# A change to a kernel

A Trainium2 kernel in Tile for eight cores. Each change is traced through the code before it is run; then its result is given, and at the end why.

## The inputs

From the reference program:

~~~python
D_MODEL = 1024
BATCH = 1
SEQ = 1024
DEPTH = 1
N_MIXERS = 3
CHUNK = 64
Q_BLOCK = 128
RMS_EPS = 1e-6
LN_EPS = 1e-5
CONV_WIDTH = D_MODEL
CONV_K = 31
FOX_HEAD_DIM = 64
FOX_HEADS = D_MODEL // FOX_HEAD_DIM
FOX_WIDTH = FOX_HEADS * FOX_HEAD_DIM
SSM_WIDTH = D_MODEL
SSM_GROUP = 16
SSM_GROUPS = SSM_WIDTH // SSM_GROUP
SSM_STATE = 64
DT_MIN = 1e-3
DT_MAX = 1e-1
N_CONV_LAYERS = len(range(0, DEPTH, N_MIXERS))
N_FOX_LAYERS = len(range(1, DEPTH, N_MIXERS))
N_SSM_LAYERS = len(range(2, DEPTH, N_MIXERS))
kernel_name = "interleaved_conv_fox_s5_trunk"
~~~

The reference program's inputs, by name, type and shape, before any split over the cores:

~~~text
x: bfloat16 [1, 1024, 1024]
norm_g: bfloat16 [1, 1024]
a_w_in: bfloat16 [1, 1024, 3072]
a_conv_w: bfloat16 [1, 31, 1024]
a_conv_b: bfloat16 [1, 1024]
a_ln_g: bfloat16 [1, 1024]
a_ln_b: bfloat16 [1, 1024]
a_w_out: bfloat16 [1, 1024, 1024]
b_w_in: bfloat16 [0, 1024, 4112]
b_f_bias: bfloat16 [0, 16]
b_q_norm: bfloat16 [0, 64]
b_k_norm: bfloat16 [0, 64]
b_w_out: bfloat16 [0, 1024, 1024]
c_w_in: bfloat16 [0, 1024, 2048]
c_log_dt: bfloat16 [0, 64]
c_a_re: bfloat16 [0, 64, 64]
c_a_im: bfloat16 [0, 64, 64]
c_b_re: bfloat16 [0, 64, 64, 16]
c_b_im: bfloat16 [0, 64, 64, 16]
c_c_re: bfloat16 [0, 64, 16, 64]
c_c_im: bfloat16 [0, 64, 16, 64]
c_d: bfloat16 [0, 1024]
c_w_glu: bfloat16 [0, 1024, 1024]
c_b_glu: bfloat16 [0, 1024]
c_w_out: bfloat16 [0, 1024, 1024]
~~~

## The kernel

This version passes the check below.

~~~python
from contextlib import ExitStack
import numpy as np
import ml_dtypes
import concourse.bass as bass
from concourse import mybir
from concourse.masks import make_identity
from concourse.libnrt import PhysicalAddress, logical_to_physical_core_id, get_dma_mask_from_physical
BF = mybir.dt.bfloat16
F32 = mybir.dt.float32
ACTF = mybir.ActivationFunctionType
ALU = mybir.AluOpType
ET = mybir.EngineType
SYNC_CLASS = mybir.DependencyClass.Sync
SYNC_REASON = mybir.DependencyReason.DATA
GROUP = [list(range(8))]
AXES = ("core_a", "core_b", "hbm")
D = 1024
KT = 8
TAPS = 31
PIECES = ((0,), (1,), (2,), (3,), (4,), (5,), (6,), (7,))
ND = 5
NT = 4 * TAPS
DEPTH = 6
QUARTERS = (0, 2, 1, 3)
PARTS = (64, 32, 32)
RMS_EPS = 1e-6
LN_EPS = 1e-5
def input_shard_spec():
    return {
        "a_conv_w": (None, None, AXES),
        "a_conv_b": (None, AXES),
    }
def const_table():
    sel = np.zeros((128, 2, 8 * ND), np.float32)
    for g in range(4):
        for tap in range(TAPS):
            for half in range(2):
                j = 30 - tap + g + 4 * half
                if j < 8 * ND:
                    sel[g * TAPS + tap, half, j] = 0.5
    chan = np.zeros((128, 16), np.float32)
    chan[np.arange(128), np.arange(128) % 16] = 1.0
    grp = np.zeros((128, 4), np.float32)
    for g in range(4):
        grp[g * TAPS:(g + 1) * TAPS, g] = 1.0
    rep = np.zeros((128, 128), np.float32)
    for g in range(4):
        rep[np.arange(TAPS), g * TAPS + np.arange(TAPS)] = 1.0
    pad = np.zeros((128, 256 - 148 - 16 * ND), np.float32)
    return np.concatenate([sel.reshape(128, -1), chan, grp, rep, pad], axis=1).astype(ml_dtypes.bfloat16)
def peers(arm):
    node = arm.node_id_4
    me = arm.logical % 8
    base = arm.logical - me
    src = logical_to_physical_core_id(arm.logical, node)
    res = []
    for r in range(8):
        d = logical_to_physical_core_id(base + r, node)
        res.append((PhysicalAddress.from_phys(d, node_id=node), get_dma_mask_from_physical(src, d)))
    return me, res
def near_far(res):
    near = [r for r in range(1, 8) if res[r][1] == 0xffff]
    return near, [r for r in range(1, 8) if r not in near]
def runs(ranks):
    spans = []
    for r in ranks:
        if spans and spans[-1][1] == r:
            spans[-1][1] = r + 1
        else:
            spans.append([r, r + 1])
    return spans
def kernel(tc, ins, outs):
    nc = tc.nc
    out = outs[0][0].rearrange("(s h) k -> s h k", h=8)
    x = ins["x"][0].rearrange("(s h) k -> h s k", h=8)
    w_in = ins["a_w_in"][0].rearrange("(kt k) n -> k kt n", k=128)
    w_out2 = ins["a_w_out"][0].rearrange("(b p h) n -> h p b n", p=128, h=2)
    w_out4 = ins["a_w_out"][0].rearrange("(b p h) n -> h p b n", p=128, h=4)
    PSUM = bass.MemoryType.PSUM
    ctab = nc.inline_tensor(const_table(), name="ctab")
    V, S, P, T = nc.vector, nc.scalar, nc.gpsimd, nc.tensor
    sync = nc.sync
    with ExitStack() as stack:
        p = stack.enter_context(tc.tile_pool(name="s", bufs=1))
        ps = stack.enter_context(tc.tile_pool(name="ps", bufs=1, space=PSUM))
        stack.enter_context(tc.manual_schedule(engines={ET.PE, ET.Activation, ET.DVE, ET.SP, ET.Pool}))
        def bank(i, name, shape, dt=F32):
            return ps.tile(shape, dt, tag=f"b{i}", name=name)
        def sb(name, shape, dt=BF):
            return p.tile(shape, dt, name=name)
        xo = sb("xo", [128, D])
        wab = [sb(f"wab{i}", [128, n, 2, 128]) for i, n in enumerate((4, 2, 2))]
        ws = [sb(f"ws{kt}", [128, 4, 2, 32]) for kt in range(KT)]
        wg = [sb(f"wg{i}", [128, D]) for i in range(KT)]
        wo = sb("wo", [128, 8, D])
        ct = sb("ct", [128, 256])
        par = sb("par", [8, 128])
        cw = sb("cw", [TAPS, 128])
        cbias = sb("cbias", [128, 128])
        lnb = sb("lnb", [128, D])
        lng = sb("lng", [128, D])
        V.memset(lnb[:], 0.0)
        identf = sb("identf", [128, 128], F32)
        make_identity(nc, identf[:])
        ident = sb("ident", [128, 128])
        V.tensor_copy(ident[:], identf[:])
        ident = ident[:]
        for arm in tc.SwitchCoreId([ET.SP], n=128):
            me = arm.logical % 8
            for i in range(2):
                sync.dma_start(out=xo[:, 512 * i:512 * i + 512], in_=x[me, :, 512 * i:512 * i + 512])
            for i, (k0, k1) in enumerate(((0, 4), (4, 6), (6, 8))):
                for a in range(2):
                    if (i, a) == (0, 1):
                        sync.dma_start(out=par[:], in_=ins["norm_g"][0].rearrange("(r c) -> r c", r=8))
                    sync.dma_start(out=wab[i][:, :, a, :], in_=w_in[:, k0:k1, a * D + me * 128:a * D + me * 128 + 128])
                if i == 0:
                    sync.dma_start(out=ct[:], in_=ctab[:, :])
                    sync.dma_start(out=cbias[:], in_=ins["a_conv_b"][0:1, :].broadcast_to([128, 128]))
        sync.dma_start(out=lnb[0:1, :], in_=ins["a_ln_b"][0:1, :])
        S.preload_act_table_set("silu_and_others")
        sel = ct[:, 0:16 * ND].rearrange("p (h j) -> p h j", h=2)
        chan = ct[:, 16 * ND:16 + 16 * ND]
        rep = ct[0:TAPS, 20 + 16 * ND:20 + 16 * ND + NT]
        hn = [sb(f"hn{i}", [128, 8, len(q), 128]) for i, q in enumerate(PIECES)]
        rall = sb("rall", [128, 8, 1], F32)
        recv = [sb(f"recv{i}", [128, 8, n]) for i, n in enumerate(PARTS)]
        G = sb("G", [128, 8, D])
        cc = stack.enter_context(tc.collective(replica_groups=GROUP, shared_outs=[t[:] for t in hn + recv + [rall, G]], sems=20))
        P.dma_start(out=cw[:], in_=ins["a_conv_w"][0])
        ones = sb("ones", [128, 128])
        V.memset(ones[:], 1.0)
        mhalf = sb("mhalf", [128, 1], F32)
        V.memset(mhalf[:], -0.5)
        uT = [sb(f"uT{o}", [128, 2, 132]) for o in range(4)]
        for o in range(4):
            V.memset(uT[o][:, :, 0:4], 0.0)
        bd = sb("bd", [128, KT, 12, 16])
        V.memset(bd[:, :, 0:4, :], 0.0)
        V.memset(bd[:, :, 8:12, :], 0.0)
        warm = bank(8, "warm", [128, 4, 128])
        def warm_up(n, dst=warm):
            for _ in range(n):
                T.matmul(dst[:, 0, :], lhsT=ident, rhs=ident, start=True, stop=True)
        warm_up(13)
        hnp = [sb(f"hno{i}", [128, n, 128]) for i, n in enumerate((1, 1, 2, 2, 2))]
        hno = [hnp[0][:, 0], hnp[1][:, 0]] + [hnp[kt // 2 + 1][:, kt % 2] for kt in range(2, 8)]
        xT = [bank(i + 1, f"xT{i}", [128, n, 128], BF) for i, n in enumerate((1, 1, 2, 2, 2))]
        for kt in range(KT):
            T.transpose(xT[kt if kt < 2 else kt // 2 + 1][:, 0 if kt < 2 else kt % 2, :], xo[:, kt * 128:(kt + 1) * 128], ident)
            if kt == 3:
                warm_up(1)
        for i in range(5):
            (V.tensor_copy if i % 2 else S.copy)(hnp[i][:], xT[i][:])
        def all_gather(i):
            inc = cc.remote_dma_broadcast_einops(
                hn[i][:].rearrange("k r t s -> k r (t s)"), hno[i],
                remote_sem=cc.sems[i], repeat="R P F -> S P R F")
            cc.wait_inc(cc.sems[i], inc, acquire=[hn[i][:]])
        for i in range(5):
            all_gather(i)
        parT = bank(6, "parT", [128, 8], BF)
        T.transpose(parT[:], par[:], ident[0:8, 0:8])
        prm = sb("prm", [128, 8], F32)
        V.tensor_copy(prm[:], parT[:])
        warm_up(7)
        ss = sb("ss", [128, 2], F32)
        sq = sb("sq", [128, D])
        V.scalar_tensor_tensor(out=sq[:, 512:], in0=xo[:, 512:], scalar=1.0 / D, in1=xo[:, 512:], op0=ALU.mult, op1=ALU.mult,
                               accum_out=ss[:, 1:2])
        def scale_w(kt):
            src = wab[max(kt // 2 - 1, 0)][:, kt if kt < 4 else kt % 2].rearrange("k a (j o) -> k o a j", o=4)
            if kt in (1, 3):
                V.tensor_scalar(out=ws[kt][:], in0=src, scalar1=prm[:, kt:kt + 1], scalar2=None, op0=ALU.mult)
            else:
                S.activation(out=ws[kt][:], in_=src, func=ACTF.Copy, scale=prm[:, kt:kt + 1])
        cwp = bank(7, "cwp", [128, 128])
        T.matmul(cwp[0:NT, :], lhsT=rep, rhs=cw[:], start=True, stop=True)
        cw4 = sb("cw4", [128, 128])
        for kt in range(2):
            scale_w(kt)
        S.copy(cw4[0:NT, :], cwp[0:NT, :])
        for kt in range(2, 4):
            scale_w(kt)
        grp = sb("grp", [128, 4], F32)
        V.tensor_copy(grp[:], ct[:, 16 + 16 * ND:20 + 16 * ND])
        for g in range(4):
            V.tensor_scalar(out=bd[0:NT, :, 4 + g, :].rearrange("p (o b) c -> p o b c", b=2),
                            in0=cw4[0:NT, :].rearrange("p (c b o) -> p o b c", b=2, o=4),
                            scalar1=grp[0:NT, g:g + 1], scalar2=None, op0=ALU.mult)
        S.activation(out=sq[:, 0:512], in_=xo[:, 0:512], func=ACTF.Square, scale=D ** -0.5, accum_out=ss[:, 0:1])
        rs = sb("rs", [128, 1], F32)
        V.tensor_scalar(out=rs[:], in0=ss[:, 0:1], scalar1=ss[:, 1:2], scalar2=RMS_EPS, op0=ALU.add, op1=ALU.add)
        rr = sb("rr", [128, 1], F32)
        P.tensor_tensor(out=rr[:], in0=rs[:], in1=mhalf[:], op=ALU.pow)
        z = [bank(1 + i, f"z{i}", [128, 8, 64]) for i in range(4)]
        def in_proj(i, os=range(4)):
            for t, kt in enumerate(PIECES[i]):
                for o in os:
                    for ph in range(8):
                        T.matmul(z[o][:, ph], lhsT=hn[i][:, ph, t, :], rhs=ws[kt][:, o].rearrange("k a j -> k (a j)"),
                                 start=(kt == 0 and ph == 0), stop=(kt == 7), skip_group_check=True)
        in_proj(0)
        inc = cc.remote_dma_broadcast_einops(rall[:].rearrange("p r o -> p r o"), rr[:], remote_sem=cc.sems[8], repeat="R P F -> S P R F")
        cc.wait_inc(cc.sems[8], inc, acquire=[rall[:]])
        rb = sb("rb", [128, 1])
        V.tensor_copy(rb[:], rr[:])
        for i in range(5, 8):
            all_gather(i)
        in_proj(1)
        tps = bank(5, "tps", [128, KT, 8 * ND])
        for b in range(KT):
            for half in range(2):
                T.matmul(tps[:, b, :], lhsT=bd[0:NT, b, 4 - 4 * half:12 - 4 * half].rearrange("p g c -> p (g c)"),
                         rhs=sel[0:NT, half, :], start=(b + half == 0), stop=(half == 1), skip_group_check=True)
        toep = sb("toep", [128, KT * ND, 8])
        V.tensor_copy(toep[:].rearrange("p a b -> p (a b)"), tps[:].rearrange("p a b -> p (a b)"))
        rqp = bank(6, "rqp", [128, 128])
        T.matmul(rqp[:], lhsT=rb[:].broadcast_to([128, 128]), rhs=ident, start=True, stop=True)
        rqb = sb("rqb", [128, 128])
        S.copy(rqb[:], rqp[:])
        hg = sb("hg", [128, KT, 128])
        def scale_own(kt):
            S.activation(out=hg[:, kt, :], in_=hno[kt], func=ACTF.Copy, scale=prm[:, kt:kt + 1])
        for kt in range(4):
            scale_own(kt)
        for kt in range(4, 8):
            scale_w(kt)
        for kt in range(4, 8):
            scale_own(kt)
        for i in range(2, 5):
            in_proj(i)
        W = [sb(f"W{o}", [128, 2 * ND, 16, 8]) for o in range(4)]
        gx = [sb(f"gx{i}", [128, 2, 128]) for i in range(4)]
        def build(eng, o):
            eng.tensor_tensor(out=W[o][:], in0=toep[:, 10 * o:10 * o + 10, None, :].broadcast_to([128, 10, 16, 8]),
                              in1=chan[:, None, :, None].broadcast_to([128, 10, 16, 8]), op=ALU.mult)
        def gate_rows(i):
            V.tensor_tensor(out=gx[i][:], in0=hg[:, 2 * i:2 * i + 2, :], in1=rqb[:, None, :].broadcast_to([128, 2, 128]), op=ALU.mult)
        build(V, 0)
        for t in [wg[i // 2][:, 512 * (i % 2):512 * (i % 2) + 1] for i in range(DEPTH)]:
            V.tensor_copy(t, W[0][:, 0, 0, 0:1])
        build(V, 2)
        build(P, 3)
        build(P, 1)
        for i in range(4):
            gate_rows(i)
        chain = []
        def load(**kw):
            i = sync.dma_start(**kw)
            if len(chain) >= DEPTH:
                tc.add_manual_dep(i.ins, chain[-DEPTH].ins.name, mybir.DependencyInfo(SYNC_CLASS, SYNC_REASON), reason="few loads in flight")
            chain.append(i)
        for i in range(KT):
            for h in range(2):
                load(out=wg[i][:, 512 * h:512 * h + 512], in_=w_in[:, i, 2 * D + 512 * h:2 * D + 512 * h + 512])
        load(out=lng[:], in_=ins["a_ln_g"][0:1, :].broadcast_to([128, D]))
        zr = [sb(f"zr{o}", [128, 8, 64]) for o in range(4)]
        th = [sb(f"th{o}", [128, 8, 32]) for o in range(4)]
        u = [sb(f"u{o}", [128, 8, 32]) for o in range(4)]
        send = [sb(f"send{i}", [128, 8, n]) for i, n in enumerate(PARTS)]
        sgT = [sb(f"sgT{i}", [128, n // 16, 128]) for i, n in enumerate(PARTS)]
        st = sb("st", [128, 3, 6], F32)
        mv = sb("mv", [128, 2], F32)
        y = [sb(f"y{n}", [128, 256]) for n in range(4)]
        def send_cols(i):
            inc = cc.remote_dma_broadcast_einops(recv[i][:], send[i][:], remote_sem=cc.sems[9 + i], rearrange="R P S F -> S P R F")
            cc.wait_inc(cc.sems[9 + i], inc, acquire=[recv[i][:]])
        zg = [bank(7, "zg0", [128, 4, 128]), bank(8, "zg1", [128, 2, 128])]
        first = (0, 4, 6, 8)
        def cols_of(ap, m):
            if m < 4:
                return ap.rearrange("k (b p h) -> k h b p", p=128, h=2)[:, 0, m]
            return ap.rearrange("k (b p h) -> k h b p", p=128, h=4)[:, 1 if m < 6 else 3, m % 2]
        def gate(kt, ms):
            for m in ms:
                i = 0 if m < 4 else 1 if m < 6 else 2
                T.matmul(zg[i][:, m - first[i], :], lhsT=cols_of(wg[kt][:], m), rhs=gx[kt // 2][:, kt % 2],
                         start=(kt == 0 and m == first[i]), stop=(kt == KT - 1), skip_group_check=True)
        def z_scale(o):
            V.tensor_tensor(out=zr[o][:], in0=z[o][:], in1=rall[:].broadcast_to([128, 8, 64]), op=ALU.mult)
            S.activation(out=th[o][:], in_=zr[o][:, :, 32:], func=ACTF.Tanh, scale=0.5)
        def glu(o):
            V.scalar_tensor_tensor(out=u[o][:], in0=th[o][:], scalar=1.0, in1=zr[o][:, :, 0:32], op0=ALU.add, op1=ALU.mult)
        def u_transpose(o, eng):
            pt = bank(5 + QUARTERS.index(o) % 2, f"pt{o}", [128, 2, 128], BF)
            for b in range(2):
                T.transpose(pt[:, b, :], u[o][:].rearrange("p h (c b) -> p (h c) b", b=2)[:, :, b], ident)
            eng(uT[o][:, :, 4:], pt[:])
        cv = [None] * 4
        def conv(o):
            cv[o] = bank(1 + o, f"cv{o}", [128, 2, 16, 8])
            for b in range(2):
                for d in range(ND):
                    T.matmul(cv[o][:, b].rearrange("p c h -> p (c h)"), lhsT=uT[o][:, b, 4 - d:132 - d],
                             rhs=W[o][:, b * ND + d].rearrange("p c h -> p (c h)"),
                             start=(b == 0 and d == 0), stop=(d == ND - 1), skip_group_check=True)
        def conv_out(o):
            if o % 2 == 0:
                dst = send[0][:].rearrange("p h (c b t) -> p t h c b", b=2, t=2)[:, o // 2]
            else:
                dst = send[1 + o // 2][:].rearrange("p h (c b) -> p h c b", b=2)
            return V.tensor_tensor(out=dst, in0=cv[o][:].rearrange("p b c h -> p h c b"),
                            in1=cbias[:].rearrange("p (c b o) -> p o c b", b=2, o=4)[:, o, None].broadcast_to([128, 8, 16, 2]), op=ALU.add)
        in_proj(5)
        for o in QUARTERS:
            in_proj(6, [o])
            in_proj(7, [o])
        a, b, c, d = QUARTERS
        z_scale(a)
        z_scale(b)
        glu(a)
        gate(0, range(6))
        gate(1, range(2))
        u_transpose(a, S.copy)
        z_scale(c)
        glu(b)
        gate(1, range(2, 6))
        gate(2, range(6))
        u_transpose(b, S.copy)
        z_scale(d)
        conv(a)
        glu(c)
        u_transpose(c, S.copy)
        conv(b)
        glu(d)
        conv_out(a)
        conv_out(b)
        send_cols(0)
        u_transpose(d, S.copy)
        conv(c)
        conv_out(c)
        send_cols(1)
        conv(d)
        last = conv_out(d)
        send_cols(2)
        chain[-DEPTH] = last
        late = []
        for n in range(4):
            cols = slice(n * 256, (n + 1) * 256)
            for m, src in ((0, w_out2[0, :, 0:2]), (2, w_out2[0, :, 2:4]), (4, w_out4[1]), (6, w_out4[3])):
                kw = dict(out=wo[:, m:m + 2, cols], in_=src[:, :, cols])
                if n == 3 and m > 0:
                    late.append(kw)
                else:
                    load(**kw)
        zg.append(bank(1, "zg2", [128, 2, 128]))
        nt = [bank(5, "nt0", [128, 4, 128]), bank(6, "nt1", [128, 2, 128]), bank(2, "nt2", [128, 2, 128])]
        for m in range(8):
            i = 0 if m < 4 else 1 if m < 6 else 2
            T.matmul(nt[i][:, m - first[i], :], lhsT=cols_of(lnb[:], m), rhs=ones[:],
                     start=(m == first[i]), stop=False, skip_group_check=True)
        for kt in range(3, KT):
            gate(kt, range(6))
        for kt in range(KT):
            gate(kt, range(6, 8))
        for i in range(3):
            S.activation(out=sgT[i][:], in_=zg[i][:], func=ACTF.Silu)
        for i in range(3):
            V.bn_stats(st[:, i, :], recv[i][:].rearrange("p r c -> p (r c)"))
            if i == 1:
                V.tensor_scalar(out=st[:, 0, 2:3], in0=st[:, 0, 2:3], scalar1=D * LN_EPS, scalar2=None, op0=ALU.add)
        V.bn_aggr(mv[:], st[:].rearrange("p a b -> p (a b)"))
        lr = sb("lr", [128, 1], F32)
        P.tensor_tensor(out=lr[:], in0=mv[:, 1:2], in1=mhalf[:], op=ALU.pow)
        xg = [sb(f"xg{i}", [128, 8 * n]) for i, n in enumerate(PARTS)]
        dl = sb("dl", [128, 128])
        sv = [sb(f"sv{i}", [128, n // 16, 128]) for i, n in enumerate(PARTS)]
        vT = [sb(f"vT{i}", [128, 2, 128]) for i in range(4)]
        yp = [[bank(3, "yp0a", [128, 128]), bank(4, "yp0b", [128, 128])]] + [[bank(b, f"yp{n}", [128, 256])] for n, b in ((1, 7), (2, 8), (3, 1))]
        gains = [lng[:].rearrange("p (i h) -> p h i", h=h)[:, o] for h, o in ((2, 0), (4, 1), (4, 3))]
        def out_proj(n):
            w = 256 // len(yp[n])
            for m in range(-1, 8):
                for i, t in enumerate(yp[n]):
                    c = slice(n * 256 + i * w, n * 256 + i * w + w)
                    T.matmul(t[:], lhsT=ident if m < 0 else vT[m // 2][:, m % 2, :], rhs=xo[:, c] if m < 0 else wo[:, m, c],
                             start=(m < 0), stop=(m == 7))
        for i in range(3):
            V.scalar_tensor_tensor(out=xg[i][:], in0=recv[i][:].rearrange("p r c -> p (r c)"), scalar=mv[:, 0:1], in1=gains[i],
                                   op0=ALU.subtract, op1=ALU.mult)
            if i == 0:
                V.tensor_scalar(out=dl[:], in0=ident, scalar1=lr[:], scalar2=None, op0=ALU.mult)
            for b in range(PARTS[i] // 16):
                T.matmul(nt[i][:, b, :], lhsT=xg[i][:, 128 * b:128 * b + 128], rhs=dl[:], start=False, stop=True, skip_group_check=True)
        for j, (i, b) in enumerate(((0, 0), (0, 2), (1, 0), (2, 0))):
            S.activation(out=sv[i][:, b:b + 2], in_=nt[i][:, b:b + 2], func=ACTF.Silu)
            V.tensor_tensor(out=vT[j][:], in0=sv[i][:, b:b + 2], in1=sgT[i][:, b:b + 2], op=ALU.mult)
        for n in range(4):
            if n == 3:
                for kw in late:
                    load(**kw)
            out_proj(n)
            for i, t in enumerate(yp[n]):
                w = 256 // len(yp[n])
                e = (S.copy if i else V.tensor_copy)(y[n][:, i * w:i * w + w], t[:])
            if n == 0:
                chain[-DEPTH] = e
        for arm in tc.SwitchCoreId([ET.Pool], n=128):
            me, res = peers(arm)
            dst, mask = res[0]
            near, far = near_far(res)
            for n in range(4):
                if me != 0:
                    cc.remote_dma(G[:, me, n * 256:(n + 1) * 256], y[n][:], remote_sem=cc.sems[(12 if mask == 0xffff else 16) + n],
                                  pid=dst.pnc, routing_id=dst.rid, dma_engine_mask=mask)
                else:
                    for grp_, sem in ((near, 12), (far, 16)):
                        cc.wait_inc(cc.sems[sem + n], sum(bin(res[r][1]).count("1") for r in grp_),
                                    acquire=[G[:, r, n * 256:(n + 1) * 256] for r in grp_])
        for arm in tc.SwitchCoreId([ET.SP, ET.Activation], n=128):
            me, res = peers(arm)
            if me == 0:
                near, far = near_far(res)
                for n in range(4):
                    S.dma_start(out=out[:, 0, n * 256:(n + 1) * 256], in_=y[n][:])
                for kind, n in ((1, 0), (2, 0), (1, 1), (2, 1), (1, 2), (2, 2), (1, 3), (2, 3)):
                    cols = slice(n * 256, (n + 1) * 256)
                    for a, b in runs(near if kind == 1 else far):
                        sync.dma_start(out=out[:, a:b, cols], in_=G[:, a:b, cols])
~~~

## The check

Each version is built for the chip and then run in the instruction-level simulator with its race detector on. The run must end, and the outputs must be finite and agree with the reference within bounds. A version can fail by a data race, a semaphore race, a deadlock, NaN or inf, wrong values, a read of memory that it has not written, or a refusal by the build. The simulator fills memory that was never written with NaN and refuses most reads of bytes that still belong to an earlier tile. Tile gives a tile its slot at its first write; tiles of one tag take their slots in the order in which the code first writes them, while other ready work may be reordered; a deadlock over slots is found when the kernel is built.

## Change 1, to the kernel above

~~~diff
--- before.py
+++ after.py
@@ -37,17 +37,14 @@
             for half in range(2):
                 j = 30 - tap + g + 4 * half
                 if j < 8 * ND:
-                    sel[g * TAPS + tap, half, j] = 0.5
+                    sel[g * TAPS + tap, half, j] = 1.0
     chan = np.zeros((128, 16), np.float32)
     chan[np.arange(128), np.arange(128) % 16] = 1.0
     grp = np.zeros((128, 4), np.float32)
     for g in range(4):
         grp[g * TAPS:(g + 1) * TAPS, g] = 1.0
-    rep = np.zeros((128, 128), np.float32)
-    for g in range(4):
-        rep[np.arange(TAPS), g * TAPS + np.arange(TAPS)] = 1.0
-    pad = np.zeros((128, 256 - 148 - 16 * ND), np.float32)
-    return np.concatenate([sel.reshape(128, -1), chan, grp, rep, pad], axis=1).astype(ml_dtypes.bfloat16)
+    pad = np.zeros((128, 256 - 20 - 16 * ND), np.float32)
+    return np.concatenate([sel.reshape(128, -1), chan, grp, pad], axis=1).astype(ml_dtypes.bfloat16)
 def peers(arm):
     node = arm.node_id_4
     me = arm.logical % 8
@@ -89,47 +86,48 @@
         def sb(name, shape, dt=BF):
             return p.tile(shape, dt, name=name)
         xo = sb("xo", [128, D])
-        wab = [sb(f"wab{i}", [128, n, 2, 128]) for i, n in enumerate((4, 2, 2))]
+        wab = [sb(f"wab{kt}", [128, 2, 128]) for kt in range(KT)]
         ws = [sb(f"ws{kt}", [128, 4, 2, 32]) for kt in range(KT)]
         wg = [sb(f"wg{i}", [128, D]) for i in range(KT)]
         wo = sb("wo", [128, 8, D])
         ct = sb("ct", [128, 256])
         par = sb("par", [8, 128])
-        cw = sb("cw", [TAPS, 128])
+        cw4 = sb("cw4", [128, 128])
         cbias = sb("cbias", [128, 128])
-        lnb = sb("lnb", [128, D])
+        lnp = sb("lnp", [128, D])
+        rowsel = sb("rowsel", [128, 2, 128])
         lng = sb("lng", [128, D])
-        V.memset(lnb[:], 0.0)
+        V.memset(lnp[:], 0.0)
         identf = sb("identf", [128, 128], F32)
         make_identity(nc, identf[:])
         ident = sb("ident", [128, 128])
         V.tensor_copy(ident[:], identf[:])
         ident = ident[:]
+        V.memset(rowsel[:], 0.0)
+        V.memset(rowsel[0:1, 0, :], 1.0)
+        V.memset(rowsel[32:33, 1, :], 1.0)
         for arm in tc.SwitchCoreId([ET.SP], n=128):
             me = arm.logical % 8
-            for i in range(2):
-                sync.dma_start(out=xo[:, 512 * i:512 * i + 512], in_=x[me, :, 512 * i:512 * i + 512])
-            for i, (k0, k1) in enumerate(((0, 4), (4, 6), (6, 8))):
-                for a in range(2):
-                    if (i, a) == (0, 1):
-                        sync.dma_start(out=par[:], in_=ins["norm_g"][0].rearrange("(r c) -> r c", r=8))
-                    sync.dma_start(out=wab[i][:, :, a, :], in_=w_in[:, k0:k1, a * D + me * 128:a * D + me * 128 + 128])
-                if i == 0:
+            sync.dma_start(out=xo[:, 0:256], in_=x[me, :, 0:256])
+            sync.dma_start(out=xo[:, 256:], in_=x[me, :, 256:])
+            for kt in range(KT):
+                sync.dma_start(out=wab[kt][:], in_=w_in[:, kt, 0:2 * D].rearrange("k (a d) -> k a d", a=2)[:, :, me * 128:me * 128 + 128])
+                if kt == 0:
+                    sync.dma_start(out=par[:], in_=ins["norm_g"][0].rearrange("(r c) -> r c", r=8))
+                elif kt == 1:
+                    sync.dma_start(out=lnp[0:1, :], in_=ins["a_ln_b"][0:1, :])
+                    sync.dma_start(out=lnp[32:33, :], in_=ins["a_ln_g"][0:1, :])
                     sync.dma_start(out=ct[:], in_=ctab[:, :])
-                    sync.dma_start(out=cbias[:], in_=ins["a_conv_b"][0:1, :].broadcast_to([128, 128]))
-        sync.dma_start(out=lnb[0:1, :], in_=ins["a_ln_b"][0:1, :])
-        S.preload_act_table_set("silu_and_others")
+            sync.dma_start(out=cbias[:], in_=ins["a_conv_b"][0:1, :].broadcast_to([128, 128]))
+        S.preload_act_table_set("sigmoid_and_others")
         sel = ct[:, 0:16 * ND].rearrange("p (h j) -> p h j", h=2)
         chan = ct[:, 16 * ND:16 + 16 * ND]
-        rep = ct[0:TAPS, 20 + 16 * ND:20 + 16 * ND + NT]
         hn = [sb(f"hn{i}", [128, 8, len(q), 128]) for i, q in enumerate(PIECES)]
         rall = sb("rall", [128, 8, 1], F32)
         recv = [sb(f"recv{i}", [128, 8, n]) for i, n in enumerate(PARTS)]
         G = sb("G", [128, 8, D])
         cc = stack.enter_context(tc.collective(replica_groups=GROUP, shared_outs=[t[:] for t in hn + recv + [rall, G]], sems=20))
-        P.dma_start(out=cw[:], in_=ins["a_conv_w"][0])
-        ones = sb("ones", [128, 128])
-        V.memset(ones[:], 1.0)
+        P.dma_start(out=cw4[0:NT, :], in_=ins["a_conv_w"][0:1].broadcast_to([4, TAPS, 128]))
         mhalf = sb("mhalf", [128, 1], F32)
         V.memset(mhalf[:], -0.5)
         uT = [sb(f"uT{o}", [128, 2, 132]) for o in range(4)]
@@ -138,14 +136,18 @@
         bd = sb("bd", [128, KT, 12, 16])
         V.memset(bd[:, :, 0:4, :], 0.0)
         V.memset(bd[:, :, 8:12, :], 0.0)
-        warm = bank(8, "warm", [128, 4, 128])
+        def cols_of(ap, m):
+            if m < 4:
+                return ap.rearrange("k (b p h) -> k h b p", p=128, h=2)[:, 0, m]
+            return ap.rearrange("k (b p h) -> k h b p", p=128, h=4)[:, 1 if m < 6 else 3, m % 2]
+        warm = bank(7, "warm", [128, 1, 128])
         def warm_up(n, dst=warm):
             for _ in range(n):
                 T.matmul(dst[:, 0, :], lhsT=ident, rhs=ident, start=True, stop=True)
         warm_up(13)
         hnp = [sb(f"hno{i}", [128, n, 128]) for i, n in enumerate((1, 1, 2, 2, 2))]
         hno = [hnp[0][:, 0], hnp[1][:, 0]] + [hnp[kt // 2 + 1][:, kt % 2] for kt in range(2, 8)]
-        xT = [bank(i + 1, f"xT{i}", [128, n, 128], BF) for i, n in enumerate((1, 1, 2, 2, 2))]
+        xT = [bank(t, f"xT{i}", [128, n, 128], BF) for i, (t, n) in enumerate(((0, 1), (1, 1), (2, 2), (3, 2), (5, 2)))]
         for kt in range(KT):
             T.transpose(xT[kt if kt < 2 else kt // 2 + 1][:, 0 if kt < 2 else kt % 2, :], xo[:, kt * 128:(kt + 1) * 128], ident)
             if kt == 3:
@@ -163,23 +165,26 @@
         T.transpose(parT[:], par[:], ident[0:8, 0:8])
         prm = sb("prm", [128, 8], F32)
         V.tensor_copy(prm[:], parT[:])
-        warm_up(7)
+        warm_up(3)
+        nt = [bank(4 + i, f"nt{i}", [128, 4, 128]) for i in range(2)]
+        for m in range(8):
+            T.matmul(nt[m // 4][:, m % 4, :], lhsT=cols_of(lnp[:], m), rhs=rowsel[:, 0, :],
+                     start=(m % 4 == 0), stop=False, skip_group_check=True)
+        lgp = [bank(6 + i, f"lgp{i}", [128, 512]) for i in range(2)]
+        for i in range(2):
+            T.matmul(lgp[i][:], lhsT=rowsel[:, 1, :], rhs=lnp[:, 512 * i:512 * i + 512], start=True, stop=True)
         ss = sb("ss", [128, 2], F32)
         sq = sb("sq", [128, D])
         V.scalar_tensor_tensor(out=sq[:, 512:], in0=xo[:, 512:], scalar=1.0 / D, in1=xo[:, 512:], op0=ALU.mult, op1=ALU.mult,
                                accum_out=ss[:, 1:2])
         def scale_w(kt):
-            src = wab[max(kt // 2 - 1, 0)][:, kt if kt < 4 else kt % 2].rearrange("k a (j o) -> k o a j", o=4)
+            src = wab[kt][:].rearrange("k a (j o) -> k o a j", o=4)
             if kt in (1, 3):
                 V.tensor_scalar(out=ws[kt][:], in0=src, scalar1=prm[:, kt:kt + 1], scalar2=None, op0=ALU.mult)
             else:
                 S.activation(out=ws[kt][:], in_=src, func=ACTF.Copy, scale=prm[:, kt:kt + 1])
-        cwp = bank(7, "cwp", [128, 128])
-        T.matmul(cwp[0:NT, :], lhsT=rep, rhs=cw[:], start=True, stop=True)
-        cw4 = sb("cw4", [128, 128])
         for kt in range(2):
             scale_w(kt)
-        S.copy(cw4[0:NT, :], cwp[0:NT, :])
         for kt in range(2, 4):
             scale_w(kt)
         grp = sb("grp", [128, 4], F32)
@@ -188,12 +193,14 @@
             V.tensor_scalar(out=bd[0:NT, :, 4 + g, :].rearrange("p (o b) c -> p o b c", b=2),
                             in0=cw4[0:NT, :].rearrange("p (c b o) -> p o b c", b=2, o=4),
                             scalar1=grp[0:NT, g:g + 1], scalar2=None, op0=ALU.mult)
+        for i in range(2):
+            S.copy(lng[:, 512 * i:512 * i + 512], lgp[i][:])
         S.activation(out=sq[:, 0:512], in_=xo[:, 0:512], func=ACTF.Square, scale=D ** -0.5, accum_out=ss[:, 0:1])
         rs = sb("rs", [128, 1], F32)
         V.tensor_scalar(out=rs[:], in0=ss[:, 0:1], scalar1=ss[:, 1:2], scalar2=RMS_EPS, op0=ALU.add, op1=ALU.add)
         rr = sb("rr", [128, 1], F32)
         P.tensor_tensor(out=rr[:], in0=rs[:], in1=mhalf[:], op=ALU.pow)
-        z = [bank(1 + i, f"z{i}", [128, 8, 64]) for i in range(4)]
+        z = [bank(i, f"z{i}", [128, 8, 64]) for i in range(4)]
         def in_proj(i, os=range(4)):
             for t, kt in enumerate(PIECES[i]):
                 for o in os:
@@ -208,14 +215,14 @@
         for i in range(5, 8):
             all_gather(i)
         in_proj(1)
-        tps = bank(5, "tps", [128, KT, 8 * ND])
+        tps = bank(6, "tps", [128, KT, 8 * ND])
         for b in range(KT):
             for half in range(2):
                 T.matmul(tps[:, b, :], lhsT=bd[0:NT, b, 4 - 4 * half:12 - 4 * half].rearrange("p g c -> p (g c)"),
                          rhs=sel[0:NT, half, :], start=(b + half == 0), stop=(half == 1), skip_group_check=True)
         toep = sb("toep", [128, KT * ND, 8])
         V.tensor_copy(toep[:].rearrange("p a b -> p (a b)"), tps[:].rearrange("p a b -> p (a b)"))
-        rqp = bank(6, "rqp", [128, 128])
+        rqp = bank(7, "rqp", [128, 128])
         T.matmul(rqp[:], lhsT=rb[:].broadcast_to([128, 128]), rhs=ident, start=True, stop=True)
         rqb = sb("rqb", [128, 128])
         S.copy(rqb[:], rqp[:])
@@ -254,42 +261,38 @@
         for i in range(KT):
             for h in range(2):
                 load(out=wg[i][:, 512 * h:512 * h + 512], in_=w_in[:, i, 2 * D + 512 * h:2 * D + 512 * h + 512])
-        load(out=lng[:], in_=ins["a_ln_g"][0:1, :].broadcast_to([128, D]))
         zr = [sb(f"zr{o}", [128, 8, 64]) for o in range(4)]
         th = [sb(f"th{o}", [128, 8, 32]) for o in range(4)]
         u = [sb(f"u{o}", [128, 8, 32]) for o in range(4)]
         send = [sb(f"send{i}", [128, 8, n]) for i, n in enumerate(PARTS)]
-        sgT = [sb(f"sgT{i}", [128, n // 16, 128]) for i, n in enumerate(PARTS)]
+        sgT = [sb(f"sgT{i}", [128, 4, 128]) for i in range(2)]
         st = sb("st", [128, 3, 6], F32)
         mv = sb("mv", [128, 2], F32)
         y = [sb(f"y{n}", [128, 256]) for n in range(4)]
         def send_cols(i):
             inc = cc.remote_dma_broadcast_einops(recv[i][:], send[i][:], remote_sem=cc.sems[9 + i], rearrange="R P S F -> S P R F")
             cc.wait_inc(cc.sems[9 + i], inc, acquire=[recv[i][:]])
-        zg = [bank(7, "zg0", [128, 4, 128]), bank(8, "zg1", [128, 2, 128])]
-        first = (0, 4, 6, 8)
-        def cols_of(ap, m):
-            if m < 4:
-                return ap.rearrange("k (b p h) -> k h b p", p=128, h=2)[:, 0, m]
-            return ap.rearrange("k (b p h) -> k h b p", p=128, h=4)[:, 1 if m < 6 else 3, m % 2]
+        zg = [bank(6 + i, f"zg{i}", [128, 4, 128]) for i in range(2)]
         def gate(kt, ms):
             for m in ms:
-                i = 0 if m < 4 else 1 if m < 6 else 2
-                T.matmul(zg[i][:, m - first[i], :], lhsT=cols_of(wg[kt][:], m), rhs=gx[kt // 2][:, kt % 2],
-                         start=(kt == 0 and m == first[i]), stop=(kt == KT - 1), skip_group_check=True)
+                T.matmul(zg[m // 4][:, m % 4, :], lhsT=cols_of(wg[kt][:], m), rhs=gx[kt // 2][:, kt % 2],
+                         start=(kt == 0 and m % 4 == 0), stop=(kt == KT - 1), skip_group_check=True)
         def z_scale(o):
             V.tensor_tensor(out=zr[o][:], in0=z[o][:], in1=rall[:].broadcast_to([128, 8, 64]), op=ALU.mult)
-            S.activation(out=th[o][:], in_=zr[o][:, :, 32:], func=ACTF.Tanh, scale=0.5)
+            S.activation(out=th[o][:], in_=zr[o][:, :, 32:], func=ACTF.Sigmoid)
         def glu(o):
-            V.scalar_tensor_tensor(out=u[o][:], in0=th[o][:], scalar=1.0, in1=zr[o][:, :, 0:32], op0=ALU.add, op1=ALU.mult)
-        def u_transpose(o, eng):
-            pt = bank(5 + QUARTERS.index(o) % 2, f"pt{o}", [128, 2, 128], BF)
+            V.tensor_tensor(out=u[o][:], in0=th[o][:], in1=zr[o][:, :, 0:32], op=ALU.mult)
+        cvp = [None] * 4
+        def u_transpose(o):
+            cvp[o] = bank(o, f"cv{o}", [128, 4, 128])
+            pt = cvp[o][:, 2:4]
             for b in range(2):
-                T.transpose(pt[:, b, :], u[o][:].rearrange("p h (c b) -> p (h c) b", b=2)[:, :, b], ident)
-            eng(uT[o][:, :, 4:], pt[:])
+                T.matmul(pt[:, b, :], lhsT=u[o][:].rearrange("p h (c b) -> p (h c) b", b=2)[:, :, b], rhs=ident,
+                         start=(b == 0), stop=True, skip_group_check=True)
+            S.copy(uT[o][:, :, 4:], pt)
         cv = [None] * 4
         def conv(o):
-            cv[o] = bank(1 + o, f"cv{o}", [128, 2, 16, 8])
+            cv[o] = cvp[o][:, 0:2].rearrange("p b (c h) -> p b c h", h=8)
             for b in range(2):
                 for d in range(ND):
                     T.matmul(cv[o][:, b].rearrange("p c h -> p (c h)"), lhsT=uT[o][:, b, 4 - d:132 - d],
@@ -300,7 +303,7 @@
                 dst = send[0][:].rearrange("p h (c b t) -> p t h c b", b=2, t=2)[:, o // 2]
             else:
                 dst = send[1 + o // 2][:].rearrange("p h (c b) -> p h c b", b=2)
-            return V.tensor_tensor(out=dst, in0=cv[o][:].rearrange("p b c h -> p h c b"),
+            return V.tensor_tensor(out=dst, in0=cv[o].rearrange("p b c h -> p h c b"),
                             in1=cbias[:].rearrange("p (c b o) -> p o c b", b=2, o=4)[:, o, None].broadcast_to([128, 8, 16, 2]), op=ALU.add)
         in_proj(5)
         for o in QUARTERS:
@@ -310,30 +313,29 @@
         z_scale(a)
         z_scale(b)
         glu(a)
+        u_transpose(a)
+        z_scale(c)
+        glu(b)
         gate(0, range(6))
         gate(1, range(2))
-        u_transpose(a, S.copy)
-        z_scale(c)
-        glu(b)
-        gate(1, range(2, 6))
-        gate(2, range(6))
-        u_transpose(b, S.copy)
+        u_transpose(b)
         z_scale(d)
         conv(a)
         glu(c)
-        u_transpose(c, S.copy)
+        u_transpose(c)
         conv(b)
         glu(d)
         conv_out(a)
+        u_transpose(d)
         conv_out(b)
         send_cols(0)
-        u_transpose(d, S.copy)
         conv(c)
         conv_out(c)
         send_cols(1)
         conv(d)
         last = conv_out(d)
         send_cols(2)
+        S.preload_act_table_set("silu_and_others")
         chain[-DEPTH] = last
         late = []
         for n in range(4):
@@ -344,18 +346,17 @@
                     late.append(kw)
                 else:
                     load(**kw)
-        zg.append(bank(1, "zg2", [128, 2, 128]))
-        nt = [bank(5, "nt0", [128, 4, 128]), bank(6, "nt1", [128, 2, 128]), bank(2, "nt2", [128, 2, 128])]
-        for m in range(8):
-            i = 0 if m < 4 else 1 if m < 6 else 2
-            T.matmul(nt[i][:, m - first[i], :], lhsT=cols_of(lnb[:], m), rhs=ones[:],
-                     start=(m == first[i]), stop=False, skip_group_check=True)
-        for kt in range(3, KT):
+        gate(1, range(2, 6))
+        for kt in range(2, 6):
             gate(kt, range(6))
-        for kt in range(KT):
-            gate(kt, range(6, 8))
-        for i in range(3):
-            S.activation(out=sgT[i][:], in_=zg[i][:], func=ACTF.Silu)
+        for i in range(2):
+            for kt in range(6, KT):
+                gate(kt, (2 * i, 2 * i + 1))
+        S.activation(out=sgT[0][:], in_=zg[0][:], func=ACTF.Silu)
+        for i in range(2, 4):
+            for kt in range(6 if i < 3 else 0, KT):
+                gate(kt, (2 * i, 2 * i + 1))
+        S.activation(out=sgT[1][:], in_=zg[1][:], func=ACTF.Silu)
         for i in range(3):
             V.bn_stats(st[:, i, :], recv[i][:].rearrange("p r c -> p (r c)"))
             if i == 1:
@@ -365,9 +366,9 @@
         P.tensor_tensor(out=lr[:], in0=mv[:, 1:2], in1=mhalf[:], op=ALU.pow)
         xg = [sb(f"xg{i}", [128, 8 * n]) for i, n in enumerate(PARTS)]
         dl = sb("dl", [128, 128])
-        sv = [sb(f"sv{i}", [128, n // 16, 128]) for i, n in enumerate(PARTS)]
+        sv = [sb(f"sv{i}", [128, 2, 128]) for i in range(4)]
         vT = [sb(f"vT{i}", [128, 2, 128]) for i in range(4)]
-        yp = [[bank(3, "yp0a", [128, 128]), bank(4, "yp0b", [128, 128])]] + [[bank(b, f"yp{n}", [128, 256])] for n, b in ((1, 7), (2, 8), (3, 1))]
+        yp = [[bank(0, "yp0a", [128, 128]), bank(1, "yp0b", [128, 128])]] + [[bank(b, f"yp{n}", [128, 256])] for n, b in ((1, 2), (2, 3), (3, 6))]
         gains = [lng[:].rearrange("p (i h) -> p h i", h=h)[:, o] for h, o in ((2, 0), (4, 1), (4, 3))]
         def out_proj(n):
             w = 256 // len(yp[n])
@@ -376,26 +377,32 @@
                     c = slice(n * 256 + i * w, n * 256 + i * w + w)
                     T.matmul(t[:], lhsT=ident if m < 0 else vT[m // 2][:, m % 2, :], rhs=xo[:, c] if m < 0 else wo[:, m, c],
                              start=(m < 0), stop=(m == 7))
+        first = (0, 4, 6)
         for i in range(3):
             V.scalar_tensor_tensor(out=xg[i][:], in0=recv[i][:].rearrange("p r c -> p (r c)"), scalar=mv[:, 0:1], in1=gains[i],
                                    op0=ALU.subtract, op1=ALU.mult)
             if i == 0:
                 V.tensor_scalar(out=dl[:], in0=ident, scalar1=lr[:], scalar2=None, op0=ALU.mult)
             for b in range(PARTS[i] // 16):
-                T.matmul(nt[i][:, b, :], lhsT=xg[i][:, 128 * b:128 * b + 128], rhs=dl[:], start=False, stop=True, skip_group_check=True)
-        for j, (i, b) in enumerate(((0, 0), (0, 2), (1, 0), (2, 0))):
-            S.activation(out=sv[i][:, b:b + 2], in_=nt[i][:, b:b + 2], func=ACTF.Silu)
-            V.tensor_tensor(out=vT[j][:], in0=sv[i][:, b:b + 2], in1=sgT[i][:, b:b + 2], op=ALU.mult)
+                m = first[i] + b
+                T.matmul(nt[m // 4][:, m % 4, :], lhsT=xg[i][:, 128 * b:128 * b + 128], rhs=dl[:], start=False, stop=True, skip_group_check=True)
+        for j in range(4):
+            S.activation(out=sv[j][:], in_=nt[j // 2][:, 2 * (j % 2):2 * (j % 2) + 2], func=ACTF.Silu)
+            V.tensor_tensor(out=vT[j][:], in0=sv[j][:], in1=sgT[j // 2][:, 2 * (j % 2):2 * (j % 2) + 2], op=ALU.mult)
         for n in range(4):
             if n == 3:
-                for kw in late:
-                    load(**kw)
+                for arm in tc.SwitchCoreId([ET.SP, ET.Activation], n=128):
+                    if arm.logical % 8 == 0:
+                        S.dma_start(out=out[:, 0, 0:256], in_=y[0][:])
+                    for kw in late:
+                        i = S.dma_start(**kw)
+                        tc.add_manual_dep(i.ins, copied.ins.name, mybir.DependencyInfo(SYNC_CLASS, SYNC_REASON), reason="after the first quarter")
             out_proj(n)
             for i, t in enumerate(yp[n]):
                 w = 256 // len(yp[n])
                 e = (S.copy if i else V.tensor_copy)(y[n][:, i * w:i * w + w], t[:])
             if n == 0:
-                chain[-DEPTH] = e
+                copied = e
         for arm in tc.SwitchCoreId([ET.Pool], n=128):
             me, res = peers(arm)
             dst, mask = res[0]
@@ -412,7 +419,7 @@
             me, res = peers(arm)
             if me == 0:
                 near, far = near_far(res)
-                for n in range(4):
+                for n in range(1, 4):
                     S.dma_start(out=out[:, 0, n * 256:(n + 1) * 256], in_=y[n][:])
                 for kind, n in ((1, 0), (2, 0), (1, 1), (2, 1), (1, 2), (2, 2), (1, 3), (2, 3)):
                     cols = slice(n * 256, (n + 1) * 256)
~~~

### Trace

1. The diff in order.
- `const_table`: `sel` 0.5 becomes 1.0, `rep` goes, `pad` becomes 256-20-80.
- Tiles: `wab` per kt, `cw4` loaded directly, `lnb` becomes `lnp`, `rowsel` is new.
- SP loads: `xo` split 256/768; `wab`, `lnp`, `ct`, `cbias` reordered.
- Activation set: sigmoid first, silu later.
- Pool DMA: `cw4[0:NT]` from a broadcast; `ones`, `rep`, `cwp` go.
- PSUM tags become b0..b7: warm b7; xT b0,b1,b2,b3,b5; parT b6; nt b4,b5 early; lgp b6,b7; z b0-3; tps b6; rqp b7; zg b6,b7; cv b0-3; yp b0,b1,b2,b3,b6.
- `lng` comes from a matmul; its load leaves `chain`.
- GLU uses Sigmoid; the `u` transposes become matmuls with fp32 output inside the cv bank.
- Gate order, `sgT`, `sv` are regrouped.
- Late `wo` loads and core 0's first output go on the Activation queue in a core switch.

2. Constant table: 80+16+4+156=256 columns, matching `ct`. `grp` is read at columns 96..99, where the table puts it. No read of `rep` remains.

3. Scaling. Previously u=(1+tanh(z/2))·a, which is 2·sigmoid(z)·a, with taps at 0.5. Now `func=ACTF.Sigmoid`, a plain multiply, and taps at 1.0. The product is equal. The gate half stays `32:` and the value half `0:32`.

4. `wab[kt]` is [128,2,128]. The source `w_in[:, kt, 0:2*D]` viewed as [128,2,1024] and cut to 128 columns has that shape. `scale_w` reads "k a (j o) -> k o a j", giving [128,4,2,32], equal to `ws[kt]`. All eight kt are loaded.

5. `cw4`: `out=cw4[0:NT, :]` is [124,128], the source `broadcast_to([4, TAPS, 128])` is [4,31,128]. Element counts agree: 4·31·128 = 124·128. Row g·31+tap receives tap, which is what `grp` and `sel[g * TAPS + tap, ...]` expect. Rows 124..127 stay unwritten, but both readers cut to `0:NT`. Is a DMA with different ranks on its two sides accepted by the builder? The Trainium skill does not state the builder's check; its descriptor text treats each side's access pattern separately, and the DRAM side may repeat a source. The SBUF side steps partitions in dim 0 only. This remains an open build risk.

6. `lnp` and `rowsel`: `V.memset(lnp[:], 0.0)` precedes the DMAs into rows 0 and 32, so no row is unwritten. `rowsel` is zeroed, then `[0:1, 0]` and `[32:33, 1]` become ones; start partitions 0 and 32 are quadrant starts. For nt, sum over k of lnp[k,col]·rowsel[k,0,s] is ln_b[col]; for lgp, rowsel[:,1] picks row 32, ln_g. Each lgp is [128,512] fp32, exactly one bank. `lng` is filled over 0..511 and 512..1023 by `S.copy` before `gains` is read.

7. nt written bits. m=0 starts b4 and m=4 starts b5; m=1..3 and 5..7 find clear bits and overwrite. Does anything else use b4 or b5 before the final accumulation? b5 held xT4, whose `S.copy` into `hnp[4]` does not depend on nt. Afterwards pt has left b5, and z, tps, rqp, zg and yp avoid both. The later `start=False` matmuls map i=0 to m=0..3, i=1 to m=4,5, i=2 to m=6,7, each adding to its bias. The PSUM page's rule of set bits accumulating covers this.

8. Early slot order. b6: parT (read into `prm`), lgp0 (copied to `lng`), tps (copied to `toep`), zg0, yp3. b7: warm, lgp1, rqp, zg1; the last `warm_up(3)` comes before lgp1. PE reaches tps only after in_proj(0) and in_proj(1). ACT does scale_w 0 and 2, then copies lgp, and needs nothing from tps first. The lnp DMA needs only the early memset. No circular wait appears.

9. cv banks with pt. `cvp[o]` is [128,4,128] fp32, 2048 bytes. The first write of bank o needs z[o] released: `z_scale(0)` precedes transpose 0, then 2, 1, 3 likewise. pt with b=0 starts the bank, b=1 overwrites through clear bits. Could conv's `start` damage pt? It clears bits, not data, and conv reads `uT`, so it follows the copy of pt anyway. conv b=1,d=0 has no start and overwrites columns 128..255, which pt (256..511) never set. d=1..4 accumulate. A matmul against identity gives u transposed exactly, in fp32.

10. Queue orders for that section. DVE: zs0, zs2, glu0, zs1, glu2, zs3, glu1, glu3, out0, out2, out1, out3. ACT: th0, th2, copy0, th1, copy2, th3, copy1, copy3. PE: t0, gates, t2, conv0, t1, conv2, t3, conv1, conv3. t3 needs glu3, which stands before out0 in DVE's order; copy0 needs t0, which needs glu0, which needs th0. All edges go forward. The early gates need `wg` loads and `gx`, neither behind PE.

11. Gate coverage. kt=0: 0..5; kt=1: 0,1 then 2..5; kt=2..5: 0..5; kt=6,7: pairs 0/1, 2/3, 4/5; i=3 runs kt=0..7 for 6,7. Each m sees eight kt. m=6 at kt=0 lacks `start`, but m=4's start cleared that bank, so it overwrites. Silu of zg0 reads b6 while PE writes b7: different banks.

12. Load chain. With 16 loads, `chain[-6]` is index 10, replaced by `last`; load 16 waits on conv_out(d), which needs no `wo`. Twelve loads for n=0..2 and one for n=3 follow, three are late.

13. Late loads. Each arm issues three `S.dma_start` into `wo[:, m:m+2, 768:1024]` for m=2,4,6, after `copied`, the `S.copy` of yp0b, defined at n=0. ACT's earlier work contains it. out_proj(3) reads these columns outside the arms, as `xo` is written in SP arms and read by PE. Arms with logical%8==0 hold one DMA more, ahead of the three. Could PE's wait count differ between arms? Tile generates the semaphores, but how it evens counts across arms is not printed. Core 0's output of `y[0]` reads both halves after their copies; the last loop starts at 1, so nothing is doubled or missing.

14. yp: b0 and b1 follow out0 and out1, b2 and b3 follow out2 and out3, b6 follows the Silu of zg0. `sv[j]` and `sgT[j//2]` columns 2(j%2) give m=2j, 2j+1, the order `vT[m // 2][:, m % 2]` expects. `ones`, `lnb` and the old `first` have no remaining readers ahead of a definition.

15. Weighing: no fault is established. Open risks are the rank mismatch of the `cw4` DMA (build refusal) and the unequal arms mid-kernel. The riskiest new access is pt sharing the conv bank, closed by `S.copy(uT[o][:, :, 4:], pt)` standing between pt and conv, whose `lhsT` is that `uT`. The forecast is a pass.

Verdict before the run: it passes the check (chance of passing: 75 in 100).

### Result

The version passed the check.

## Why change 1 passed

A near version read memory that it had not written, or went out of bounds:

~~~text
concourse.bass_interp.WorkerFailure: Worker process crashed during simulation: 1 (exit code 1), 2 (exit code 1), 3 (exit code 1), 4 (exit code 1), 5 (exit code 1), 6 (exit code 1), 7 (exit code 1), 8 (exit code 1)
Worker 1 raised ValueError: cw4_130: access pattern [[3968, 4], [1, 3968]] at element offset 0, with 2-byte elements, spans bytes [0, 7936) of each partition, counted from the tensor's first byte there, but the tensor's bytes there are [0, 256). On trn2 a run past the end does not wrap into the next partition: it lands on whatever is allocated after the tensor in the same one. Keep the access inside the tensor, or allocate one tensor that covers the whole range
[cut]
~~~

From that version to this one:

~~~diff
--- before.py
+++ after.py
@@ -128,5 +128,5 @@
         G = sb("G", [128, 8, D])
         cc = stack.enter_context(tc.collective(replica_groups=GROUP, shared_outs=[t[:] for t in hn + recv + [rall, G]], sems=20))
-        P.dma_start(out=cw4[0:NT, :].rearrange("(g t) c -> g t c", g=4), in_=ins["a_conv_w"][0:1].broadcast_to([4, TAPS, 128]))
+        P.dma_start(out=cw4[0:NT, :], in_=ins["a_conv_w"][0:1].broadcast_to([4, TAPS, 128]))
         mhalf = sb("mhalf", [128, 1], F32)
         V.memset(mhalf[:], -0.5)
~~~

The place that decides is the one DMA that fills four copies of the taps: `P.dma_start(out=cw4[0:NT, :], in_=ins["a_conv_w"][0:1].broadcast_to([4, TAPS, 128]))`. `cw4` has one 256-byte row per partition (128 elements of 2 bytes). The destination is a plain [124, 128] slice, so dim 0 steps one row over 124 partitions and each run is 128 elements. The fourfold repeat and the split into 4 and 31 stand only on the DRAM side, where a source may repeat; 4·31·128 equals 124·128.

The near version differs only in the destination: `.rearrange("(g t) c -> g t c", g=4)`. That puts the tap, 31 rows, behind dim 0. Its message shows the result: `[[3968, 4], [1, 3968]]`, with 3968 = 31·128, so dim 0 keeps 4 entries and the taps fold into one run of 3968 elements, 7936 bytes against the tensor's 256. The message states the rule that decides it, and the Trainium skill's DMA and SBUF pages agree: partitions come from dim 0, and a run past the row's end stays in the same partition. On a chip the skill describes such an access as running and mis-addressing; not run here.

The trace in hindsight. The forecast was right. Step 5 decided it: "The SBUF side steps partitions in dim 0 only" is what the near version breaks. The result settles that step's open build doubt, since [124, 128] against [4, 31, 128] was accepted, and step 13's doubt over arms of unequal length, which had rested on unprinted builder behaviour.

Step 10 is false in "neither behind PE": `gx` multiplies by `rqb`, copied from `rqp`, and the first `wg` writes copy from `W[0]`, built from `toep`, copied from `tps`; PE writes both. Those matmuls precede the gates in PE's order, so its conclusion of no backward edge stands. Step 5's "both readers" counts one too many: only the `bd` loop reads `cw4`, and it does cut to `0:NT`. The other counts hold: 16 loads before `chain[-DEPTH] = last`, then 12 and one, three late, and eight kt for each m.

To carry over. When a DMA replicates rows into SBUF, check that its SBUF side keeps partitions in dim 0 with each run inside one row, and that the repeat and any split of the partition axis stand on the DRAM side.
